# A change to a kernel

A Trainium2 kernel in Tile. Each change is traced through the code before it is run; then its result is given, and at the end why.

## The inputs

From the reference program:

~~~python
D_MODEL = 2048
BATCH = 1
SEQ = 256
DEPTH = 1
N_MIXERS = 2
N_HEADS = 16
HEAD_DIM = D_MODEL // N_HEADS
MOBA_BLOCK = 256
MOBA_TOPK = 3
Q_CHUNK = 64
CONV_WIDTH = 31
N_GROUPS = 4
EXPERTS_PER_GROUP = 8
TOP_K_EXPERTS = 2
D_EXPERT = D_MODEL // 4
LN_EPS = 1e-5
NEG_INF = -1e30
DEEPNORM_ALPHA = (2.0 * DEPTH) ** 0.25
DEEPNORM_BETA = (8.0 * DEPTH) ** -0.25
N_ATTN_LAYERS = (DEPTH + N_MIXERS - 1) // N_MIXERS
N_CONV_LAYERS = DEPTH // N_MIXERS
kernel_name = "hybrid_moba_conformer_hmoe_deepnorm"
_drawn_inputs = setup_inputs
def setup_inputs(seed: int = 0) -> dict:
    key = jax.random.key(seed)
    ks = jax.random.split(key, 24)
    D, F, G, E = D_MODEL, D_EXPERT, N_GROUPS, EXPERTS_PER_GROUP
    f32 = jnp.float32
    nrm = lambda k, shape, s: jax.random.normal(k, shape, f32) * s
    ones_n = lambda k, shape: 1.0 + 0.02 * jax.random.normal(k, shape, f32)
    qkv_scale = jnp.concatenate([jnp.ones((2 * D,), f32), jnp.full((D,), DEEPNORM_BETA, f32)])
    return {
        "x": jax.random.normal(ks[0], (BATCH, SEQ, D), f32),
        "attn_w_qkv": nrm(ks[1], (N_ATTN_LAYERS, D, 3 * D), D ** -0.5) * qkv_scale,
        "attn_w_o": nrm(ks[2], (N_ATTN_LAYERS, D, D), DEEPNORM_BETA * D ** -0.5),
        "conv_w_pw1": nrm(ks[3], (N_CONV_LAYERS, D, 2 * D), D ** -0.5),
        "conv_b_pw1": nrm(ks[4], (N_CONV_LAYERS, 2 * D), 0.02),
        "conv_w_dw": nrm(ks[5], (N_CONV_LAYERS, CONV_WIDTH, D), CONV_WIDTH ** -0.5),
        "conv_b_dw": nrm(ks[6], (N_CONV_LAYERS, D), 0.02),
        "conv_ln_g": ones_n(ks[7], (N_CONV_LAYERS, D)),
        "conv_ln_b": nrm(ks[8], (N_CONV_LAYERS, D), 0.02),
        "conv_w_pw2": nrm(ks[9], (N_CONV_LAYERS, D, D), DEEPNORM_BETA * D ** -0.5),
        "mix_ln_g": ones_n(ks[10], (DEPTH, D)),
        "mix_ln_b": nrm(ks[11], (DEPTH, D), 0.02),
        "moe_w_grp": nrm(ks[12], (DEPTH, D, G), D ** -0.5),
        "moe_b_grp": nrm(ks[13], (DEPTH, G), 0.01),
        "moe_w_rt": nrm(ks[14], (DEPTH, D, G, E), D ** -0.5),
        "moe_b_rt": nrm(ks[15], (DEPTH, G, E), 0.01),
        "moe_w_gate": nrm(ks[16], (DEPTH, G, E, D, F), D ** -0.5),
        "moe_w_up": nrm(ks[17], (DEPTH, G, E, D, F), D ** -0.5),
        "moe_w_down": nrm(ks[18], (DEPTH, G, E, F, D), DEEPNORM_BETA * F ** -0.5),
        "ffn_ln_g": ones_n(ks[19], (DEPTH, D)),
        "ffn_ln_b": nrm(ks[20], (DEPTH, D), 0.02),
    }
def setup_inputs(seed=0):
    import zlib
    import numpy as np
    out = dict(_drawn_inputs(seed))
    spreads = {}
    factors = {'moe_b_grp': 25.932, 'moe_b_rt': 29.125, 'ffn_ln_g': 8.497, 'ffn_ln_b': 8.367}
    for name, (base, spread) in spreads.items():
        noise = np.random.default_rng([zlib.crc32(name.encode()), seed]).standard_normal(out[name].shape)
        drawn = base * np.exp(spread * noise) if base else spread * noise
        out[name] = __import__('jax').numpy.asarray(drawn.astype(out[name].dtype))
    for name, factor in factors.items():
        out[name] = (out[name] * factor).astype(out[name].dtype)
    return out
~~~

## The kernel

This version passes the check below. Parts that the changes do not touch are left out, as marked.

~~~python
from contextlib import ExitStack, nullcontext
import concourse.bass as bass
import concourse.tile as tile
from concourse import mybir
from concourse._compat import with_exitstack
from concourse.masks import make_identity
F32 = mybir.dt.float32
F32R = mybir.dt.float32r
BF16 = mybir.dt.bfloat16
I32 = mybir.dt.int32
AF = mybir.ActivationFunctionType
ALU = mybir.AluOpType
AX = mybir.AxisListType
P = 128
D = 2048
NT = 2
NCH = D // P
GRP = 4
# ... lines 19 to 37 stand in the diff
    def __call__(self):
        self.n += 1
        return self.items[(self.n - 1) % len(self.items)]
@with_exitstack
def hybrid_kernel(ctx: ExitStack, tc: tile.TileContext, x, w_qkv, w_o, ln1_g, ln1_b, w_grp, b_grp,
                  w_rt, b_rt, w_gate, w_up, w_down, ln2_g, ln2_b, out):
    nc = tc.nc
    cst = ctx.enter_context(tc.tile_pool(name="cst", bufs=1))
    big = ctx.enter_context(tc.tile_pool(name="big", bufs=1))
    sm = ctx.enter_context(tc.tile_pool(name="sm", bufs=2))
    pp = ctx.enter_context(tc.tile_pool(name="pp", bufs=1, space=bass.MemoryType.PSUM))
    def slot(i, shape, name, dt=F32):
        return big.tile(shape, dt, name=name, tag=f"s{i}")
    def bank(i, shape, name, dt=F32):
        return pp.tile(shape, dt, name=name, tag=f"b{i}")
    x_v = x[0].rearrange("(tt p) d -> tt p d", p=P)
    xs = [slot(S_X[tt], [P, D], f"xs{tt}") for tt in range(NT)]
    ring1 = Rot(S_RING)
    def load_x(j):
        for tt in range(NT):
            nc.sync.dma_start(out=xs[tt][:, j * 512:(j + 1) * 512], in_=x_v[tt][:, j * 512:(j + 1) * 512])
    def load_w(w, j, col, width, name, pieces=1):
        nch = D // width
        t = slot(ring1(), [P, nch, width], name)
        src = w[0].rearrange("(j c p) n -> j p c n", c=nch, p=P)[j]
# ... lines 63 to 70 left out
    ident = cst.tile([P, P], F32, name="ident")
    make_identity(nc, ident)
    tmp = slot(S_TMP, [P, D], "tmp")
    dist = tmp[:, 0:384]
    wr = tmp[:, 384:960].rearrange("p (c r) -> p c r", c=NCH)
    gw = tmp[:, 960:1536].rearrange("p (c r) -> p c r", c=NCH)
    ones = tmp[:, 1536:1664]
    brow = tmp[0:1, 1664:1664 + NR]
    gbs = tmp[:, 1728:1728 + 2 * NR].rearrange("p (i r) -> p i r", i=2)
    gbn = tmp[:, 1856:1856 + 2 * NCH].rearrange("p (i c) -> p i c", i=2)
    dist_i = sm.tile([P, 384], I32, name="dist_i", tag="pr")
    nc.gpsimd.iota(dist_i[:, 0:128], pattern=[[1, 128]], base=0, channel_multiplier=-1)
    nc.gpsimd.iota(dist_i[:, 128:384], pattern=[[1, 256]], base=-128, channel_multiplier=-1)
    nc.gpsimd.tensor_copy(dist, dist_i)
    nc.gpsimd.affine_select(out=dist[:, 0:128], in_=dist[:, 0:128], pattern=[[-1, 128]],
# ... lines 86 to 100 stand in the diff
    def transpose_x(c2):
        pt = bank(tb(), [P, 2, 256], f"xt{c2}")
        for cc in range(2):
            for tt in range(NT):
                c = 2 * c2 + cc
                nc.tensor.transpose(pt[:, cc, tt * P:(tt + 1) * P], xs[tt][:, c * P:(c + 1) * P], ident)
        i, k = divmod(2 * c2, 8)
        nc.scalar.copy(xh[i][:, k:k + 2, :], pt)
        nc.vector.tensor_sub(xl[i][:, k:k + 2, :], pt, xh[i][:, k:k + 2, :].bitcast(F32))
    ws = Rot(S_WS)
    def split_w(wt, half, name, pieces=1):
        nch, width = wt.shape[1:]
        t = slot(ws(), [P, 2, nch // 2, width], name, F32R)
        src = wt[:, half * nch // 2:(half + 1) * nch // 2, :]
# ... lines 115 to 128 left out
        return tc.manual_schedule(engines={mybir.EngineType.Activation, mybir.EngineType.DVE, mybir.EngineType.PE})
    def project(g):
        qk = slot(S_QK[g % 2], [P, 2, 4, 256], f"qk{g}")
        v = vall[:, g % 2]
        for part in range(3):
            with first_order() if g == part == 0 else nullcontext():
# ... lines 135 to 137 left out
                for j in range(4):
                    wt = first[j] if g == 0 and part == 0 else load_w(w_qkv, j, part * D + g * 512, 512, f"w{g}_{part}_{j}")
                    for half in range(2):
# ... lines 141 to 143 left out
                        for cc in range(2):
                            c = 4 * j + 2 * half + cc
                            i, k = divmod(c, 8)
                            st, sp = c == 0, c == NCH - 1
# ... lines 148 to 166 left out
    def head(g, hh, qk, v):
# ... lines 168 to 171 left out
        pr = sm.tile([P, 384], F32, name=f"pr{h}", tag="pr")
        nc.vector.scalar_tensor_tensor(pr, dist, 2.0 ** (-(h + 1) / 2.0), s, op0=ALU.mult, op1=ALU.add)
        st = sm.tile([P, 3, 2], F32, name=f"st{h}", tag="st")
        for tt in range(NT):
# ... lines 176 to 179 left out
        for tt in range(NT):
# ... lines 181 to 184 left out
        ptv = sm.tile([P, 384], F32, name=f"ptv{h}", tag="ptv")
# ... lines 186 to 193 left out
    for g in range(4):
# ... lines 195 to 197 left out
        if g == 0:
            nc.sync.dma_start(out=wr[:, :, 0:GRP], in_=w_grp[0].rearrange("(c p) g -> p c g", p=P))
            nc.sync.dma_start(out=wr[:, :, GRP:NR], in_=w_rt[0].rearrange("(c p) g e -> p c (g e)", p=P))
            gb16 = cst.tile([NCH, 4, P], F32, name="gb16")
            gbp = cst.tile([P, 2, 4, 4], F32, name="gbp")
# ... lines 203 to 209 left out
            ones_b = cst.tile([P, P], BF16, name="ones_b")
# ... lines 211 to 220 left out
            iota1, desc32 = iotas[:, 0:CAP], iotas[:, CAP:]
            before = cst.tile([P, EPG, EPG], F32, name="before")
# ... lines 223 to 225 left out
            eps_t = cst.tile([P, 1], F32, name="eps_t")
            nc.gpsimd.memset(eps_t, EPS)
        if g == 1:
            gbt = bank(6, [P, 2, NCH], "gbt")
            for i in range(2):
                nc.tensor.transpose(gbt[:, i, :], gb16[:, i, :], ident[:NCH, :NCH])
            nc.vector.tensor_copy(gbn, gbt)
            nc.gpsimd.tensor_mul(gw, wr, gbn[:, 0, :].unsqueeze(2).to_broadcast([P, NCH, NR]))
            nc.gpsimd.tensor_mul(wr, wr, gbn[:, 1, :].unsqueeze(2).to_broadcast([P, NCH, NR]))
            nc.vector.tensor_reduce(gbs[:, 0, :], gw.rearrange("p c e -> p e c"), axis=AX.X, op=ALU.add)
            nc.vector.tensor_reduce(gbs[:, 1, :], wr.rearrange("p c e -> p e c"), axis=AX.X, op=ALU.add)
            gb_ps = bank(7, [P, 2, NR], "gb_ps")
            nc.tensor.matmul(gb_ps[:, 0, :], ones, gbs[:, 0, :], start=True, stop=True)
            nc.tensor.matmul(gb_ps[:, 1, :], ones, gbs[:, 1, :], start=True, stop=False)
# ... lines 240 to 245 stand in the diff
        return cst.tile([P, NT, *shape], dt, name=name)
    mv, rstd, nmr, negmu, lg = t2("mv", 2), t2("rstd"), t2("nmr"), t2("negmu"), t2("lg", NR)
    def moments(tt):
        nc.vector.bn_aggr(mv[:, tt, :], stats[:, tt].rearrange("p n s -> p (n s)"))
        nc.vector.tensor_scalar_mul(negmu[:, tt:tt + 1], mv[:, tt, 0:1], -1.0)
    order = ExitStack()
    blocks = [(0, 512), (512, 512), (1024, 512), (1536, 256), (1792, 256)]
    stats = cst.tile([P, NT, len(blocks), 6], F32, name="stats")
    tb = Rot([4, 5])
    for n, (col, width) in enumerate(blocks):
        ps = [bank(accb(), [P, 512], f"wo{n}_{i}") for i in range(2)]
        nch = D // width
        for j in range(NCH // nch):
# ... lines 259 to 268 left out
        cs = slice(col, col + width)
        final = n == len(blocks) - 1
        if final:
            order.enter_context(tc.manual_schedule(
                engines={mybir.EngineType.DVE, mybir.EngineType.Activation, mybir.EngineType.Pool}))
        for tt in range(NT):
# ... lines 275 to 278 left out
        for c in range(col // P, (col + width) // P, 2):
            rt = sm.tile([P, NT, 2, P], F32, name=f"rts{c}", tag="ptv")
# ... lines 281 to 288 left out
            if final:
                for tt in range(NT):
                    nc.scalar.activation(rstd[:, tt:tt + 1], mv[:, tt, 1:2], AF.Sqrt, bias=eps_t)
                    nc.scalar.copy(rt[:, tt], pts[tt])
            else:
                nc.scalar.copy(rt, pt)
            for tt in range(NT):
                for cc in range(2):
                    nc.tensor.matmul(lps[tt], rt[:, tt, cc], gw[:, c + cc, :], start=c + cc == 0, stop=c + cc == NCH - 1)
    for tt in range(NT):
        i = slice(tt, tt + 1)
        nc.vector.reciprocal(rstd[:, i], rstd[:, i])
        nc.vector.tensor_mul(nmr[:, i], negmu[:, i], rstd[:, i])
# ... lines 302 to 322 stand in the diff
        return a.to_broadcast([P, NT, *shape])
    lgg = lg[:, :, 0:GRP]
    lge = lg[:, :, GRP:NR].rearrange("p t (g e) -> p t g e", g=GRP)
    gm, tg, mx, ohg = t2("gm"), t2("tg", GRP), t2("mx"), t2("ohg", GRP)
    nc.vector.tensor_reduce(gm, lgg, axis=AX.X, op=ALU.max)
    nc.vector.tensor_tensor(tg, lgg, bc(gm, GRP), op=ALU.is_equal)
    nc.vector.tensor_mul(tg, tg, desc32[:, 0:GRP].unsqueeze(1).to_broadcast([P, NT, GRP]))
    nc.vector.tensor_reduce(mx, tg, axis=AX.X, op=ALU.max)
    nc.vector.tensor_tensor(ohg, tg, bc(mx, GRP), op=ALU.is_equal)
    le, rk8, sel8 = t2("le", EPG), t2("rk8", EPG), t2("sel8", EPG)
    pick = sm.tile([P, NT, GRP, EPG], F32, name="pick", tag="pr")
    nc.vector.tensor_mul(pick, lge, bc(ohg, GRP, EPG))
    nc.vector.tensor_reduce(le, pick.rearrange("p t g e -> p t e g"), axis=AX.X, op=ALU.add)
    ge = sm.tile([P, 2, NT, EPG, EPG], F32, name="ge", tag="pr")
    gt, eq = ge[:, 0], ge[:, 1]
    vj = le.unsqueeze(2).to_broadcast([P, NT, EPG, EPG])
    vi = bc(le, EPG, EPG)
    nc.vector.tensor_tensor(eq, vj, vi, op=ALU.is_equal)
    nc.vector.tensor_tensor(gt, vj, vi, op=ALU.is_gt)
    nc.vector.tensor_mul(eq, eq, before.unsqueeze(1).to_broadcast([P, NT, EPG, EPG]))
    nc.vector.tensor_add(gt, gt, eq)
    nc.vector.tensor_reduce(rk8, gt, axis=AX.X, op=ALU.add)
    nc.vector.tensor_scalar(sel8, rk8, 2.0, None, op0=ALU.is_lt)
    sel = t2("sel", GRP, EPG, dt=BF16)
    nc.vector.tensor_mul(sel, bc(ohg, GRP, EPG), sel8.unsqueeze(2).to_broadcast([P, NT, GRP, EPG]))
    selv = sel.rearrange("p t g e -> p t (g e)")
    rps = bank(2, [P, NT + 1, NE], "rps")
    nc.tensor.matmul(rps[:, 0, :], tri_b, selv[:, 0, :], start=True, stop=True)
    nc.tensor.matmul(rps[:, 1, :], ones_b, selv[:, 0, :], start=True, stop=False)
    last_rps = nc.tensor.matmul(rps[:, 1, :], tri_b, selv[:, 1, :], start=False, stop=True)
    rank1 = t2("rank1", NE)
# ... lines 354 to 433 stand in the diff
            c = 4 * n + i
# ... lines 435 to 468 stand in the diff
        nc.vector.tensor_sub(le0, le, bc(mx, EPG))
        nc.vector.tensor_sub(eg, lgg, bc(gm, GRP))
        nc.scalar.activation(le0, le0, AF.Exp)
        nc.scalar.activation(eg, eg, AF.Exp)
        nc.vector.tensor_mul(le0, le0, sel8)
        nc.vector.tensor_reduce(es, le0, axis=AX.X, op=ALU.add)
        nc.vector.tensor_reduce(den, eg, axis=AX.X, op=ALU.add)
        nc.vector.tensor_mul(den, den, es)
        nc.vector.reciprocal(den, den)
# ... lines 478 to 512 stand in the diff
                                skip_runtime_bounds_check_because="512 choices in passes of 64 leave at most 7")
        with tc.For_i(0, n_pass, 1, iteration_sync="staggered"):
            pk = sm.tile([P, 4, NE], F32, name="pk", tag="ptv")
            pi = sm.tile([P, 2], F32, name="pi", tag="gs")
            pe = sm.tile([P, 1], I32, name="pe", tag="st")
            nc.vector.scalar_tensor_tensor(pk[:, 0], left, 0.0, desc32, op0=ALU.is_gt, op1=ALU.mult)
            nc.vector.tensor_reduce(pi[:, 0:1], pk[:, 0], axis=AX.X, op=ALU.max)
            nc.vector.tensor_scalar(pk[:, 1], desc32, pi[:, 0:1], None, op0=ALU.is_equal)
            nc.vector.tensor_scalar(pi[:, 1:2], pi[:, 0:1], -1.0, float(NE), op0=ALU.mult, op1=ALU.add)
            nc.vector.tensor_copy(pe, pi[:, 1:2])
            nc.vector.scalar_tensor_tensor(left, pk[:, 1], -float(CAP), left, op0=ALU.mult, op1=ALU.add)
            sg = sm.tile([P, 2, NT], F32, name="sg", tag="st")
            for tt in range(NT):
                nc.vector.tensor_mul(pk[:, 2], rank2[:, tt], pk[:, 1])
                nc.vector.tensor_reduce(sg[:, 0, tt:tt + 1], pk[:, 2], axis=AX.X, op=ALU.add)
# ... lines 528 to 622 stand in the diff
                                               accum_out=sums[:, tt, n:n + 1])
                nc.vector.tensor_scalar_mul(st[:, 1:2], sums[:, tt, n:n + 1], 1.0 / width)
                nc.scalar.activation(cb[:, 0:width], xs[tt][:, cs], AF.Square, scale=-1.0, bias=st[:, 1:2], accum_out=st[:, 2:3])
            else:
                i = 2 * n - ACT_STATS
                nc.vector.tensor_add(xs[tt][:, cs], xs[tt][:, cs], cb[:, 0:width])
                nc.vector.bn_stats(stats2[:, tt, i:i + 2].rearrange("p a s -> p (a s)"), xs[tt][:, cs])
    for n in range(len(blocks)):
        last_down(n)
        if n == 0:
            for i in range(ACT_STATS):
                nc.gpsimd.memset(stats2[:, :, i, 0], float(blocks[i][1]))
            nc.scalar.activation(warm, ht[:, 0, 0:1], AF.Sqrt, scale=0.0)
# ... lines 636 to 638 left out
    def part(tt, n):
        cs = slice(n * 512, (n + 1) * 512)
        return xs[tt][:, cs], g2[:, cs], b2[:, cs]
    def centre(tt, n):
        t, g_, _ = part(tt, n)
        nc.vector.scalar_tensor_tensor(t, t, mv[:, tt, 0:1], g_, op0=ALU.subtract, op1=ALU.mult)
    def scale(tt, n):
        t, _, b_ = part(tt, n)
        nc.vector.scalar_tensor_tensor(t, t, rstd[:, tt:tt + 1], b_, op0=ALU.mult, op1=ALU.add)
        store(tt, n)
    def gain(tt, n):
        t, g_, _ = part(tt, n)
        nc.scalar.activation(t, t, AF.Identity, scale=rstd[:, tt:tt + 1], bias=nmr[:, tt:tt + 1])
        nc.gpsimd.tensor_mul(t, t, g_)
    def shift(tt, n):
        t, _, b_ = part(tt, n)
        nc.vector.tensor_add(t, t, b_)
# ... lines 656 to 683 stand in the diff
def kernel(**inputs):
    import numpy as _np
    import concourse.bacc as _bacc
    import concourse.tile as _tile
    from concourse import mybir as _mybir
    from concourse.bass_utils import run_bass_kernel_spmd as _run
    nc = _bacc.Bacc("TRN2", target_bir_lowering=False, num_devices=1)
    arrays, args = {}, []
    for name in _INS:
        a = _np.ascontiguousarray(inputs[name])
        arrays[f"in_{name}_dram"] = a
        args.append(nc.dram_tensor(f"in_{name}_dram", a.shape, _mybir.dt.from_np(a.dtype), kind="ExternalInput").ap())
    for i, (shape, dtype) in enumerate(_OUTS):
        dt = _mybir.dt.from_np(_np.dtype(dtype))
        args.append(nc.dram_tensor(f"out_{i}_dram", shape, dt, kind="ExternalOutput").ap())
# ... lines 699 to 703 left out
~~~

## The check

Each version is built for the chip and then run in the instruction-level simulator with its race detector on. The run must end, and the outputs must be finite and agree with the reference within bounds. A version can fail by a data race, a semaphore race, a deadlock, NaN or inf, wrong values, a read of memory that it has not written, or a refusal by the build. The simulator fills memory that was never written with NaN and refuses most reads of bytes that still belong to an earlier tile. Tile gives a tile its slot at its first write; tiles of one tag take their slots in the order in which the code first writes them, while other ready work may be reordered; a deadlock over slots is found when the kernel is built.

## Change 1, to the kernel above

~~~diff
--- before.py
+++ after.py
@@ -19,19 +19,20 @@
 EPG = 8
 NE = GRP * EPG
 NR = GRP + NE
-NQ = NE // 4
+NP = NE // 2
 CAP = 64
 ACT_STATS = 4
-WARM1 = (54, 8)
-LAST_BEFORE = 1
+WARM1 = (108, 16)
+LOOP_AFTER = 2
+LOOP_SLOTS = 4
 MIX = ((1, 2, 3), (2, 3))
 ALPHA = 2.0 ** 0.25
 EPS = 1e-5
 SCALE = P ** -0.5
 S_X, S_XH, S_XL, S_OH, S_OL, S_QK, S_WS = (0, 1), (2, 3), (4, 5), (6, 7), (8, 9), (10, 11), (12, 13, 14)
 S_TMP, S_V, S_RING = 15, 23, tuple(range(16, 23))
-S_XNH, S_XNL, S_XG, S_O2, S_YS = S_XH, S_XL, S_OH, 12, 14
-S_RING2_EARLY, S_RING2_LATE = (10, 11, 23), (8, 9, 13, 15)
+S_XN, S_XG, S_YS = S_OH, 12, 13
+S_EARLY, S_LATE = S_XH + S_XL + S_QK + (S_V,), S_OL + (14, S_TMP)
 class Rot:
     def __init__(self, items):
         self.items, self.n = list(items), 0
@@ -86,15 +87,16 @@
                             compare_op=ALU.is_ge, fill=-1e31, base=0, channel_multiplier=1)
     nc.gpsimd.affine_select(out=dist[:, 128:384], in_=dist[:, 128:384], pattern=[[-1, 256]],
                             compare_op=ALU.is_ge, fill=-1e31, base=128, channel_multiplier=1)
-    zero = tmp[:, 1920:2048].bitcast(BF16)
-    nc.vector.memset(tmp[:, 1920:2048], 0.0)
+    zeros = cst.tile([P, P // 2], F32, name="zeros")
+    nc.vector.memset(zeros, 0.0)
+    zero = zeros.bitcast(BF16)
     def keep_warm(n, b, a):
         t = bank(b, [P, a.shape[1]], f"idle{b}")
         for i in range(n):
             nc.tensor.matmul(t, a[:, 0:P], a, start=i == 0, stop=i == n - 1)
-    keep_warm(18, 0, zero)
+    keep_warm(36, 0, zero)
     warm = cst.tile([P, 1], F32, name="warm")
-    nc.scalar.activation(warm, tmp[:, 1920:1921], AF.Exp)
+    nc.scalar.activation(warm, zeros[:, 0:1], AF.Exp)
     xh = [slot(s, [P, 8, 256], f"xh{i}", F32R) for i, s in enumerate(S_XH)]
     xl = [slot(s, [P, 8, 256], f"xl{i}", F32R) for i, s in enumerate(S_XL)]
     tb = Rot([4, 5, 6, 7])
@@ -240,6 +242,7 @@
             nc.tensor.matmul(gb_ps[:, 1, :], ones[0:1, :], brow, start=False, stop=True)
             gb_bc = cst.tile([P, 2, NR], F32, name="gb_bc")
             nc.vector.tensor_copy(gb_bc, gb_ps)
+            nc.gpsimd.tensor_scalar_mul(gb16[:, 1, :], gb16[:, 1, :], ALPHA)
     nc.scalar.activation(warm, last_st[:, 1, 0:1], AF.Sqrt)
     lps = [bank(6 + tt, [P, NR], f"lps{tt}") for tt in range(NT)]
     def t2(name, *shape, dt=F32):
@@ -302,21 +305,46 @@
         nc.vector.scalar_tensor_tensor(lg[:, tt], gb_bc[:, 0], negmu[:, i], lps[tt], op0=ALU.mult, op1=ALU.add)
         nc.vector.scalar_tensor_tensor(lg[:, tt], lg[:, tt], rstd[:, i], gb_bc[:, 1], op0=ALU.mult, op1=ALU.add)
     keep_warm(WARM1[0], 0, zero)
-    xnh = [slot(s, [P, 4, 4, P], f"xnh{tt}", F32R) for tt, s in enumerate(S_XNH)]
-    xnl = [slot(s, [P, 4, 4, P], f"xnl{tt}", F32R) for tt, s in enumerate(S_XNL)]
-    def halves(n):
-        return [(xs[tt][:, n * 512:(n + 1) * 512], xnh[tt][:, n], xnl[tt][:, n]) for tt in range(NT)]
-    def normalise(n):
-        for tt, (t, high, _) in enumerate(halves(n)):
-            nc.scalar.activation(t, t, AF.Identity, scale=rstd[:, tt:tt + 1], bias=nmr[:, tt:tt + 1])
-            nc.scalar.copy(high, t.rearrange("p (a c) -> p c a", c=4))
-    def rest(n, eng):
-        for t, high, low in halves(n):
-            eng.tensor_sub(low, t.rearrange("p (a c) -> p c a", c=4), high.bitcast(F32))
-    normalise(0)
-    rest(0, nc.gpsimd)
-    normalise(1)
-    rest(1, nc.gpsimd)
+    wg_v = w_gate[0].rearrange("g e (j p c) f -> (g e) j p c f", j=4, c=4)
+    wu_v = w_up[0].rearrange("g e (j p c) f -> (g e) j p c f", j=4, c=4)
+    wd_v = w_down[0].rearrange("g e (k p) d -> (g e) k p d", p=P)
+    wdc_v = w_down[0].rearrange("g e (k p) d -> (g e) p k d", p=P)
+    done = (48 + sum(NCH * w // D for _, w in blocks)) % len(S_RING)
+    ring2 = Rot(S_EARLY + S_RING[done:] + S_RING[:done] + S_LATE)
+    n_ring = len(ring2.items)
+    pieces = []
+    for pr in range(NP):
+        for e in (2 * pr, 2 * pr + 1):
+            for j in range(4):
+                pieces += [(("g", e, j), [wg_v[e, j]]), (("u", e, j), [wu_v[e, j]])]
+        if pr < NP - 1:
+            for k in range(4):
+                pieces += [(("d", e, k), [wd_v[e, k]]) for e in (2 * pr, 2 * pr + 1)]
+    pieces += [(("v", 2, 0), None), (("v", 3, 0), None)]
+    for n, (col, width) in enumerate(blocks):
+        srcs = [wdc_v[e][:, :, col:col + width] for e in (NE - 2, NE - 1)]
+        pieces += [(("l", n, i), [src]) for i, src in enumerate(srcs)] if width == 512 else [(("l", n, 0), srcs)]
+    held, n_used = {}, 0
+    def load(srcs, name, i=None):
+        shape = [P, D] if srcs is None else list(srcs[0].shape) if len(srcs) == 1 else [P, len(srcs), *srcs[0].shape[1:]]
+        t = slot(ring2() if i is None else i, shape, name)
+        for k, src in enumerate(srcs or []):
+            nc.sync.dma_start(out=t if len(srcs) == 1 else t[:, k], in_=src)
+        return t
+    def advance(room=None):
+        while len(held) < len(pieces) and len(held) - n_used < (room or n_ring):
+            key, srcs = pieces[len(held)]
+            held[key] = load(srcs, "w{}{}_{}".format(*key))
+    def used(n, room=None):
+        nonlocal n_used
+        n_used += n
+        advance(room)
+    advance()
+    xn = [slot(s, [P, 4, 4, P], f"xn{tt}") for tt, s in enumerate(S_XN)]
+    for n in range(4):
+        for tt in range(NT):
+            nc.scalar.activation(xn[tt][:, n], xs[tt][:, n * 512:(n + 1) * 512].rearrange("p (a c) -> p c a", c=4),
+                                 AF.Identity, scale=rstd[:, tt:tt + 1], bias=nmr[:, tt:tt + 1])
     def bc(a, *shape):
         while len(a.shape) < len(shape) + 2:
             a = a.unsqueeze(len(a.shape))
@@ -354,80 +382,87 @@
     with tc.issue_after(last_rps.ins):
         keep_warm(WARM1[1], 0, zero)
     nc.vector.scalar_tensor_tensor(rank1, rps[:, 0:NT], 1.0, selv, op0=ALU.add, op1=ALU.mult)
-    o2all = slot(S_O2, [P, 2, NT, 4, 2, CAP], "o2all", F32R)
-    def onehots(q, dups=range(2)):
-        o2 = o2all[:, q % 2]
-        for dup in dups:
+    def onehots(p):
+        o2 = sm.tile([P, NT, 2, CAP], F32, name=f"o2_{p}", tag="o2")
+        for tt in range(NT):
+            nc.vector.tensor_tensor(o2[:, tt], iota1.unsqueeze(1).to_broadcast([P, 2, CAP]),
+                                    rank1[:, tt, 2 * p:2 * p + 2].unsqueeze(2).to_broadcast([P, 2, CAP]), op=ALU.is_equal)
+        return o2
+    left = cst.tile([P, NE], F32, name="left")
+    more = cst.tile([P, NE], F32, name="more")
+    passes = cst.tile([P, 1], F32, name="passes")
+    passes_i = cst.tile([P, 1], I32, name="passes_i")
+    rank2 = t2("rank2", NE)
+    def count_passes():
+        nc.vector.tensor_scalar_add(left, rps[:, 2, :], -float(CAP))
+        nc.vector.tensor_scalar(more, left, 0.0, None, op0=ALU.is_gt)
+        for i in range(1, NT * P // CAP - 1):
+            nc.vector.scalar_tensor_tensor(more, left, float(i * CAP), more, op0=ALU.is_gt, op1=ALU.add)
+        nc.vector.tensor_reduce(passes, more, axis=AX.X, op=ALU.add)
+        nc.vector.tensor_copy(passes_i, passes)
+        nc.vector.tensor_scalar_add(rank2, rank1, -float(CAP))
+    sides = (slice(0, CAP), slice(CAP, P))
+    gub, mb, yb = Rot([0, 1]), Rot([2, 3]), (4, 5, 6, 7)
+    def gather(c2, xg, o2, name):
+        m = o2.shape[2] * CAP
+        pg = bank(mb(), [P, 2, m], f"pg{name}_{c2}")
+        for cc in range(2):
+            n, c = divmod(2 * c2 + cc, 4)
             for tt in range(NT):
-                nc.vector.tensor_tensor(o2[:, tt, :, dup], iota1.unsqueeze(1).to_broadcast([P, 4, CAP]),
-                                        rank1[:, tt, 4 * q:4 * q + 4].unsqueeze(2).to_broadcast([P, 4, CAP]), op=ALU.is_equal)
-        return o2
-    wg_v = w_gate[0].rearrange("g e (j p c) f -> (g e) j p c f", j=4, c=4)
-    wu_v = w_up[0].rearrange("g e (j p c) f -> (g e) j p c f", j=4, c=4)
-    wd_v = w_down[0].rearrange("g e (k p) d -> (g e) k p d", p=P)
-    wdc_v = w_down[0].rearrange("g e (k p) d -> (g e) p k d", p=P)
-    gub, gab, cob = Rot([0, 1]), Rot([4, 5]), Rot([6, 7])
-    n_wo = sum(NCH * w // D for _, w in blocks)
-    done = (48 + n_wo) % len(S_RING)
-    ring2 = Rot(S_RING2_EARLY + S_RING[done:] + S_RING[:done] + S_RING2_LATE)
-    def load(src, name, ring=None):
-        t = slot((ring or ring2)(), list(src.shape), name)
-        nc.sync.dma_start(out=t, in_=src)
-        return t
-    def gather(j, xg, o2, ne, name):
-        for c2 in range(2 * j, 2 * j + 2):
-            pg = bank(gab(), [P, 2, ne, CAP], f"pg{name}_{c2}")
-            for cc in range(2):
-                n, c = divmod(2 * c2 + cc, 4)
-                for tt in range(NT):
-                    rhs = o2[:, tt, 0:ne, 0, :]
-                    nc.tensor.matmul(pg[:, cc], xnh[tt][:, n, c, :], rhs, start=tt == 0, stop=False)
-                    nc.tensor.matmul(pg[:, cc], xnl[tt][:, n, c, :], rhs, start=False, stop=tt == 1)
-            for cc in range(2):
-                n, c = divmod(2 * c2 + cc, 4)
-                g_, b_ = gbp[:, 0, n, c:c + 1], gbp[:, 1, n, c:c + 1]
-                if c2 % 2:
-                    nc.vector.tensor_scalar(xg(n, c), pg[:, cc], g_, b_, op0=ALU.mult, op1=ALU.add)
-                else:
-                    nc.scalar.activation(xg(n, c), pg[:, cc], AF.Identity, scale=g_, bias=b_)
-    def slots_of(e, ei, o2, gates, ot=None, rows=slice(0, P)):
-        m = bank(gab(), [P, 512], f"m{e}")
-        dup = [o2[:, tt, ei].rearrange("p a s -> p (a s)").bitcast(F32) for tt in range(NT)]
-        for tt in range(NT):
-            nc.tensor.transpose(m[:, tt * P:(tt + 1) * P], dup[tt], ident)
-        for tt in range(NT):
-            nc.tensor.matmul(m[:, 256:257], dup[tt], gates[:, tt], start=tt == 0, stop=tt == 1)
-        if ot is None:
-            ot = sm.tile([P, 256], F32R, name=f"ot{e}", tag="pr")
-        gs = sm.tile([P, 1], F32, name=f"gs{e}", tag="gs")
-        nc.scalar.copy(ot[rows], m[rows, 0:256])
-        nc.vector.tensor_copy(gs, m[:, 256:257])
+                nc.tensor.matmul(pg[:, cc], xn[tt][:, n, c, :], o2[:, tt].rearrange("p e s -> p (e s)"),
+                                 start=tt == 0, stop=tt == 1)
+        for cc in range(2):
+            n, c = divmod(2 * c2 + cc, 4)
+            g_, b_ = gbp[:, 0, n, c:c + 1], gbp[:, 1, n, c:c + 1]
+            to = xg[:, 2 * c2 + cc].rearrange("p e s -> p (e s)")
+            if c2 % 2:
+                nc.vector.tensor_scalar(to, pg[:, cc], g_, b_, op0=ALU.mult, op1=ALU.add)
+            else:
+                nc.scalar.activation(to, pg[:, cc], AF.Identity, scale=g_, bias=b_)
+    def slots_of(name, o2, gates):
+        m = bank(mb(), [P, 512], f"m{name}")
+        ne = o2.shape[2]
+        rows = ne * CAP
+        flat = [o2[:, tt].rearrange("p e s -> p (e s)") for tt in range(NT)]
+        for tt in range(NT):
+            nc.tensor.transpose(m[0:rows, tt * P:(tt + 1) * P], flat[tt], ident)
+        for tt in range(NT):
+            nc.tensor.matmul(m[0:rows, 256:256 + ne], flat[tt], gates[:, tt], start=tt == 0, stop=tt == 1)
+        ot = sm.tile([P, 256], F32R, name=f"ot{name}", tag="pr")
+        gs = sm.tile([P, 1], F32, name=f"gs{name}", tag="gs")
+        nc.scalar.copy(ot[0:rows], m[0:rows, 0:256])
+        for i in range(ne):
+            nc.vector.tensor_copy(gs[sides[i]], m[sides[i], 256 + i:257 + i])
         return ot, gs
-    def gate_up(e, j, gu, xg, srcs, ring=None):
-        wg, wu = [load(srcs[i][j], f"w{e}_{i}_{j}", ring) for i in range(2)]
+    def gate_up(gu, side, xg, j, wg, wu):
         for c in range(4):
             st, sp = j == 0 and c == 0, j == 3 and c == 3
-            nc.tensor.matmul(gu[0:CAP], xg(j, c), wg[:, c, :], start=st, stop=sp, skip_group_check=True)
-            nc.tensor.matmul(gu[CAP:P], xg(j, c), wu[:, c, :], start=st, stop=sp, skip_group_check=True)
-    def hidden(e, gu, gs, ht=None):
-        hs = sm.tile([P, 512], F32, name=f"hs{e}", tag="ptv")
-        nc.scalar.activation(hs[CAP:P], gu[0:CAP], AF.Silu)
-        nc.vector.scalar_tensor_tensor(hs[CAP:P], hs[CAP:P], gs[CAP:P], gu[CAP:P], op0=ALU.mult, op1=ALU.mult)
-        hp = bank(gab(), [P, 4, CAP], f"hp{e}")
+            for w, to in ((wg, sides[1 - side]), (wu, sides[side])):
+                nc.tensor.matmul(gu[to], xg(4 * j + c), w[:, c, :], start=st, stop=sp, skip_group_check=True)
+    def hidden(gu, side, gs, hs):
+        own, other = sides[side], sides[1 - side]
+        nc.scalar.activation(hs[own], gu[other], AF.Silu)
+        nc.vector.scalar_tensor_tensor(hs[own], hs[own], gs[own], gu[own], op0=ALU.mult, op1=ALU.mult)
+    def transpose_hidden(hs, name, rows=P):
+        hp = bank(mb(), [P, 4, rows], f"hp{name}")
         for k in range(4):
-            nc.tensor.transpose(hp[:, k, :], hs[CAP:P, k * P:(k + 1) * P], ident[CAP:P, CAP:P])
-        if ht is None:
-            ht = sm.tile([P, 4, CAP], F32, name=f"ht{e}", tag="ht")
+            nc.tensor.transpose(hp[:, k, :], hs[0:rows, k * P:(k + 1) * P], ident[0:rows, 0:rows])
+        ht = sm.tile([P, 4, rows], F32, name=f"ht{name}", tag="ptv")
         nc.scalar.copy(ht, hp)
         return ht
-    def add_rows(e, ot, yh, yl, half, col, width, banks=cob):
-        lo = CAP * half
-        for tt in range(NT):
-            cb = bank(banks(), [P, 512], f"cb{e}_{col}_{tt}")
-            lhs = ot[lo:lo + CAP, tt * P:(tt + 1) * P]
-            nc.tensor.matmul(cb[:, 0:width], lhs, yh[lo:lo + CAP], start=True, stop=False)
-            nc.tensor.matmul(cb[:, 0:width], lhs, yl[lo:lo + CAP], start=False, stop=True)
-            nc.vector.tensor_add(xs[tt][:, col:col + width], xs[tt][:, col:col + width], cb[:, 0:width])
+    def split_rows(y, ys, width=512, rows=P):
+        nc.scalar.copy(ys[0:rows, 0, 0:width], y[0:rows, 0:width])
+        nc.vector.tensor_sub(ys[0:rows, 1, 0:width], y[0:rows, 0:width], ys[0:rows, 0, 0:width].bitcast(F32))
+    def scatter(cb, ot, ys, tt, width=512, rows=P):
+        lhs = ot[0:rows, tt * P:(tt + 1) * P]
+        nc.tensor.matmul(cb[:, 0:width], lhs, ys[0:rows, 0, 0:width], start=True, stop=False)
+        nc.tensor.matmul(cb[:, 0:width], lhs, ys[0:rows, 1, 0:width], start=False, stop=True)
+    def add_rows(name, n, ot, ys, rows=P):
+        for tt in range(NT):
+            cb = bank(yb[(2 * n + tt) % 4], [P, 512], f"cb{name}_{n}_{tt}")
+            scatter(cb, ot, ys, tt, rows=rows)
+            t = xs[tt][:, n * 512:(n + 1) * 512]
+            nc.vector.tensor_add(t, t, cb)
     def rows_of(vec, n, b, name):
         t = bank(b, [P, 512], name)
         for i in range(4):
@@ -435,34 +470,15 @@
             nc.tensor.matmul(t[:, i * P:(i + 1) * P], ident[0:NCH, c:c + 1].to_broadcast([NCH, P]), gb16[:, vec, :],
                              start=True, stop=True)
         return t
-    def residual(after):
-        with tc.issue_after(after):
-            for n in range(4):
-                cs = slice(n * 512, (n + 1) * 512)
-                g_ = rows_of(0, n, cob(), f"g1_{n}")
-                b_ = rows_of(1, n, cob(), f"b1_{n}")
-                for tt in range(NT):
-                    nc.vector.scalar_tensor_tensor(xs[tt][:, cs], xs[tt][:, cs], ALPHA, g_, op0=ALU.mult, op1=ALU.mult)
-                    nc.vector.scalar_tensor_tensor(xs[tt][:, cs], b_, ALPHA, xs[tt][:, cs], op0=ALU.mult, op1=ALU.add)
-    def down(e, ht, ot, srcs, ring=None):
-        y = [bank(2 + i, [P, 512], f"y{e}_{i}") for i in range(2)]
-        for k in range(4):
-            wd = load(srcs[2][k], f"wd{e}_{k}", Rot([S_YS]) if e == 0 and k == 3 else ring)
-            for n in (0, 2, 1, 3):
-                lo = CAP * (n // 2)
-                last = nc.tensor.matmul(y[n % 2][lo:lo + CAP], ht[:, k, :], wd[:, n * 512:(n + 1) * 512],
-                                 start=k == 0, stop=k == 3, skip_group_check=True)
-        if e == 0:
-            residual(last.ins)
-        ys = slot(S_YS, [P, 2, 2, 512], f"ys{e}", F32R)
-        for i in range(2):
-            nc.scalar.copy(ys[:, 0, i], y[i])
-            nc.vector.tensor_sub(ys[:, 1, i], y[i], ys[:, 0, i].bitcast(F32))
-        for n in (0, 2, 1, 3):
-            add_rows(e, ot, ys[:, 0, n % 2], ys[:, 1, n % 2], n // 2, n * 512, 512)
-    def new_xg(q):
-        t = [slot(s, [P, 8, 4, CAP], f"xg{q}_{i}") for i, s in enumerate(S_XG)]
-        return t, lambda n, c: t[n // 2][:, 4 * (n % 2) + c]
+    arstd = t2("arstd")
+    def residual(n):
+        cs = slice(n * 512, (n + 1) * 512)
+        g_ = rows_of(0, n, yb[(2 * n) % 4], f"g1_{n}")
+        b_ = rows_of(1, n, yb[(2 * n + 1) % 4], f"b1_{n}")
+        for tt in range(NT):
+            i = slice(tt, tt + 1)
+            nc.vector.scalar_tensor_tensor(xs[tt][:, cs], xs[tt][:, cs], negmu[:, i], g_, op0=ALU.add, op1=ALU.mult)
+            nc.vector.scalar_tensor_tensor(xs[tt][:, cs], xs[tt][:, cs], arstd[:, i], b_, op0=ALU.mult, op1=ALU.add)
     def gates():
         le0, eg, es, den = t2("le0", EPG), t2("eg", GRP), t2("es"), t2("den")
         nc.vector.tensor_reduce(mx, le, axis=AX.X, op=ALU.max)
@@ -478,35 +494,8 @@
         nc.vector.tensor_mul(le0, le0, bc(den, EPG))
         gate = t2("gate", GRP, EPG)
         nc.vector.tensor_mul(gate, bc(ohg, GRP, EPG), le0.unsqueeze(2).to_broadcast([P, NT, GRP, EPG]))
+        nc.vector.tensor_scalar_mul(arstd, rstd, ALPHA)
         return gate.rearrange("p t g e -> p t (g e)")
-    o2 = onehots(0, (0,))
-    xgt, xg_all = new_xg(0)
-    gu0 = bank(gub(), [P, 512], "gu0")
-    for j in range(4):
-        gather(j, xg_all, o2, 4, 0)
-        gate_up(0, j, gu0, lambda n, c: xg_all(n, c)[:, 0], (wg_v[0], wu_v[0], wd_v[0]))
-        if j < 2:
-            normalise(j + 2)
-            rest(j + 2, nc.vector)
-        if j == 0:
-            onehots(0, (1,))
-        if j == 1:
-            gatef = gates()
-    order.close()
-    for tt in range(NT):
-        nc.tensor.matmul(rps[:, 2, :], ones_b, selv[:, tt, :], start=tt == 0, stop=tt == 1)
-    left = cst.tile([P, NE], F32, name="left")
-    more = cst.tile([P, NE], F32, name="more")
-    passes = cst.tile([P, 1], F32, name="passes")
-    passes_i = cst.tile([P, 1], I32, name="passes_i")
-    rank2 = t2("rank2", NE)
-    nc.vector.tensor_scalar_add(left, rps[:, 2, :], -float(CAP))
-    nc.vector.tensor_scalar(more, left, 0.0, None, op0=ALU.is_gt)
-    for i in range(1, NT * P // CAP - 1):
-        nc.vector.scalar_tensor_tensor(more, left, float(i * CAP), more, op0=ALU.is_gt, op1=ALU.add)
-    nc.vector.tensor_reduce(passes, more, axis=AX.X, op=ALU.add)
-    nc.vector.tensor_copy(passes_i, passes)
-    nc.vector.tensor_scalar_add(rank2, rank1, -float(CAP))
     def further_passes(free):
         ring = Rot(free[1:])
         n_pass = nc.values_load(passes_i[0:1, 0:1], min_val=0, max_val=8,
@@ -528,95 +517,114 @@
                 nc.vector.tensor_mul(pk[:, 3], gatef[:, tt], pk[:, 1])
                 nc.vector.tensor_reduce(sg[:, 1, tt:tt + 1], pk[:, 3], axis=AX.X, op=ALU.add)
                 nc.vector.scalar_tensor_tensor(rank2[:, tt], pk[:, 1], -float(CAP), rank2[:, tt], op0=ALU.mult, op1=ALU.add)
-            o2x = o2all[:, NQ % 2]
-            for dup in range(2):
-                for tt in range(NT):
-                    nc.vector.tensor_scalar(o2x[:, tt, 0, dup], iota1, sg[:, 0, tt:tt + 1], None, op0=ALU.is_equal)
+            o2x = sm.tile([P, NT, 1, CAP], F32, name="o2x", tag="o2")
+            for tt in range(NT):
+                nc.vector.tensor_scalar(o2x[:, tt, 0], iota1, sg[:, 0, tt:tt + 1], None, op0=ALU.is_equal)
             er = nc.sync.value_load(pe[0:1, 0:1], min_val=0, max_val=NE - 1)
             one = bass.ds(er, 1)
-            held = slot(free[0], [P, D], "held")
-            xgx = held[:, 0:1024].rearrange("p (n c s) -> p n c s", n=4, c=4)
-            htx = held[:, 1024:1280].rearrange("p (k s) -> p k s", k=4)
-            srcs = ([wg_v[one, j].rearrange("o p c f -> p (o c) f") for j in range(4)],
-                    [wu_v[one, j].rearrange("o p c f -> p (o c) f") for j in range(4)],
-                    [wd_v[one, k].rearrange("o p d -> p (o d)") for k in range(4)])
-            ot, gs = slots_of("x", 0, o2x, sg[:, 1, :].unsqueeze(2))
+            spare = slot(free[0], [P, D], "spare")
+            xgx = spare[:, 0:1024].rearrange("p (n e s) -> p n e s", n=NCH, e=1)
+            ysx = spare[:, 1024:2048].rearrange("p (a c) -> p a c", a=2).bitcast(F32R)
+            ot, gs = slots_of("x", o2x, sg[:, 1, :].unsqueeze(2))
             gu = bank(gub(), [P, 512], "gux")
+            hs = sm.tile([P, 512], F32, name="hsx", tag="ptv")
+            for c2 in range(8):
+                gather(c2, xgx, o2x, "x")
             for j in range(4):
-                gather(j, lambda n, c: xgx[:, n, c].unsqueeze(1), o2x, 1, "x")
-                gate_up("x", j, gu, lambda n, c: xgx[:, n, c], srcs, ring)
-            down("x", hidden("x", gu, gs, htx), ot, srcs, ring)
-    hts = []
-    for e in range(NE):
-        q, ei = divmod(e, 4)
-        srcs = (wg_v[e], wu_v[e], wd_v[e])
-        if e:
-            gu0 = bank(gub(), [P, 512], f"gu{e}")
-            if e == NE - 2:
-                g2, b2 = (slot(ring2(), [P, D], name) for name in ("g2", "b2"))
-                ring2 = Rot([ring2() for _ in ring2.items[2:]])
+                wg, wu = [load([v[one, j].rearrange("o p c f -> p (o c) f")], f"x{i}_{j}", ring())
+                          for i, v in enumerate((wg_v, wu_v))]
+                gate_up(gu, 0, lambda c: xgx[:, c, 0], j, wg, wu)
+            hidden(gu, 0, gs, hs)
+            ht = transpose_hidden(hs, "x", CAP)
+            y = [bank(yb[n], [P, 512], f"yx_{n}") for n in range(4)]
+            for k in range(4):
+                wd = load([wd_v[one, k].rearrange("o p d -> p (o d)")], f"xd_{k}", ring())
                 for n in range(4):
-                    for vec, t in ((2, g2), (3, b2)):
-                        nc.scalar.copy(t[:, n * 512:(n + 1) * 512], rows_of(vec, n, gab(), f"r2_{n}_{vec}"))
+                    nc.tensor.matmul(y[n][0:CAP], ht[:, k, :], wd[:, n * 512:(n + 1) * 512], start=k == 0, stop=k == 3,
+                                     skip_group_check=True)
+            for n in range(4):
+                split_rows(y[n], ysx, rows=CAP)
+                add_rows("x", n, ot, ysx, CAP)
+    ys_all = slot(S_YS, [P, 2, 2, 512], "ys_all", F32R)
+    o2 = onehots(0)
+    xg = slot(S_XG, [P, NCH, 2, CAP], "xg0")
+    for c2 in range(8):
+        gather(c2, xg, o2, 0)
+    gatef = gates()
+    for tt in range(NT):
+        nc.tensor.matmul(rps[:, 2, :], ones_b, selv[:, tt, :], start=tt == 0, stop=tt == 1)
+    count_passes()
+    order.enter_context(tc.manual_schedule(engines={mybir.EngineType.PE, mybir.EngineType.SP}))
+    rest = None
+    for p in range(NP):
+        gu = [bank(gub(), [P, 512], f"gu{p}_{i}") for i in range(2)]
+        hs = sm.tile([P, 512], F32, name=f"hs{p}", tag="ptv")
+        for side in range(2):
+            e = 2 * p + side
             for j in range(4):
-                gate_up(e, j, gu0, lambda n, c: xg_all(n, c)[:, ei], srcs)
-        if e == NE - 1:
-            last_wd = []
-            def load_last(col, width):
-                if width == 512:
-                    last_wd.append([load(wdc_v[i][:, :, col:col + width], f"wd{i}_{col}") for i in (e - 1, e)])
-                else:
-                    t = slot(ring2(), [P, 2, 4, width], f"wd{col}")
-                    last_wd.append([t[:, 0], t[:, 1]])
-                    for i in range(2):
-                        nc.sync.dma_start(out=t[:, i], in_=wdc_v[e - 1 + i][:, :, col:col + width])
-            for col, width in blocks[:LAST_BEFORE]:
-                load_last(col, width)
-            further_passes([ring2() for _ in range(4)])
-            for col, width in blocks[LAST_BEFORE:]:
-                load_last(col, width)
-        if e < NE - 2:
-            ot, gs = slots_of(e, ei, o2, gatef[:, :, e:e + 1])
+                gate_up(gu[side], side, lambda c: xg[:, c, side], j, held["g", e, j], held["u", e, j])
+                used(2, n_ring - (LOOP_SLOTS if p == LOOP_AFTER else 0))
+                if p == 0 and side == 0:
+                    residual(j)
+                if side == 0 and rest is not None:
+                    rest(j)
+                if p == NP - 1 and side == 1:
+                    for vec in (2, 3):
+                        nc.scalar.copy(held["v", vec, 0][:, j * 512:(j + 1) * 512], rows_of(vec, j, yb[vec], f"r2_{j}_{vec}"))
+            if side == 0:
+                ot, gs = slots_of(p, o2, gatef[:, :, 2 * p:2 * p + 2])
+            hidden(gu[side], side, gs, hs)
+        if p + 1 < NP:
+            o2 = onehots(p + 1)
+            xg = slot(S_XG, [P, NCH, 2, CAP], f"xg{p + 1}")
+            for c2 in range(8):
+                gather(c2, xg, o2, p + 1)
+                if c2 == 5:
+                    ht = transpose_hidden(hs, p)
         else:
-            if e == NE - 2:
-                ot = sm.tile([P, 256], F32R, name="ot_last", tag="pr")
-            lo = CAP * (e - NE + 2)
-            _, gs = slots_of(e, ei, o2, gatef[:, :, e:e + 1], ot, slice(lo, lo + CAP))
-        ht = hidden(e, gu0, gs)
-        if ei == 2 and q + 1 < NQ:
-            o2_next = onehots(q + 1)
-        if ei == 3 and q + 1 < NQ:
-            o2 = o2_next
-            xgt, xg_all = new_xg(q + 1)
-            for j in range(4):
-                gather(j, xg_all, o2, 4, q + 1)
-        if e < NE - 2:
-            down(e, ht, ot, srcs)
-        else:
-            hts.append(ht)
+            ht = transpose_hidden(hs, p)
+        if p == NP - 1:
+            break
+        y = [bank(yb[n], [P, 512], f"y{p}_{n}") for n in range(4)]
+        for k in range(4):
+            for n in range(4):
+                for side in range(2):
+                    nc.tensor.matmul(y[n][sides[side]], ht[:, k, sides[side]], held["d", 2 * p + side, k][:, n * 512:(n + 1) * 512],
+                                     start=k == 0, stop=k == 3, skip_group_check=True)
+            used(2, n_ring - (LOOP_SLOTS if p == LOOP_AFTER else 0))
+        def rest(n, p=p, y=y, ot=ot):
+            ys = ys_all[:, n % 2]
+            split_rows(y[n], ys)
+            add_rows(p, n, ot, ys)
+        if p == LOOP_AFTER:
+            for n in range(4):
+                rest(n)
+            rest = None
+            further_passes([ring2() for _ in range(LOOP_SLOTS)])
+            ring2.n -= LOOP_SLOTS
+            advance()
     out_v = out[0].rearrange("(tt p) d -> tt p d", p=P)
     stats2 = stats.rearrange("p t n (h s) -> p t (n h) s", h=2)[:, :, 0:10 - ACT_STATS]
     sums = stats[:, :, 4, 0:4]
-    yb, last_cob, lys = Rot([2, 3]), Rot([6, 7, 0, 1]), []
+    g2, b2 = held["v", 2, 0], held["v", 3, 0]
+    last_y, last_cob, lys = Rot([4, 5]), Rot([6, 7, 0, 1]), []
     def last_down(n):
         col, width = blocks[n]
-        y = bank(yb(), [P, 512], f"y{e}_{n}")
+        y = bank(last_y(), [P, 512], f"y{p}_{n}")
+        wd = [held["l", n, i] for i in range(2)] if width == 512 else [held["l", n, 0][:, i] for i in range(2)]
         for k in range(4):
             for i in range(2):
-                nc.tensor.matmul(y[CAP * i:CAP * i + CAP, 0:width], hts[i][:, k, :], last_wd[n][i][:, k, :], start=k == 0,
+                nc.tensor.matmul(y[sides[i], 0:width], ht[:, k, sides[i]], wd[i][:, k, :], start=k == 0,
                                  stop=k == 3, skip_group_check=True)
-        ys = slot((S_XNH + S_XNL)[n % 4], [P, 2, 512], f"ys{e}_{n}", F32R)
-        nc.scalar.copy(ys[:, 0, 0:width], y[:, 0:width])
-        nc.vector.tensor_sub(ys[:, 1, 0:width], y[:, 0:width], ys[:, 0, 0:width].bitcast(F32))
+        ys = slot((*S_XN, S_XG, S_YS)[n % 4], [P, 2, 512], f"ys{p}_{n}", F32R)
+        split_rows(y, ys, width)
         lys.append(ys)
     def last_add(n):
         col, width = blocks[n]
         cs, ys = slice(col, col + width), lys[n]
         for tt in range(NT):
-            cb = bank(last_cob(), [P, 512], f"cb{e}_{col}_{tt}")
-            lhs = ot[:, tt * P:(tt + 1) * P]
-            nc.tensor.matmul(cb[:, 0:width], lhs, ys[:, 0, 0:width], start=True, stop=False)
-            nc.tensor.matmul(cb[:, 0:width], lhs, ys[:, 1, 0:width], start=False, stop=True)
+            cb = bank(last_cob(), [P, 512], f"cb{p}_{col}_{tt}")
+            scatter(cb, ot, ys, tt, width)
             if n < ACT_STATS:
                 st = stats2[:, tt, n]
                 nc.vector.scalar_tensor_tensor(xs[tt][:, cs], cb[:, 0:width], 1.0, xs[tt][:, cs], op0=ALU.mult, op1=ALU.add,
@@ -656,28 +664,28 @@
         store(tt, n)
     def store(tt, n):
         nc.sync.dma_start(out=out_v[tt][:, n * 512:(n + 1) * 512], in_=xs[tt][:, n * 512:(n + 1) * 512])
-    with tc.manual_schedule(engines={mybir.EngineType.DVE, mybir.EngineType.Activation, mybir.EngineType.Pool}):
-        for tt in range(NT):
-            nc.vector.bn_aggr(mv[:, tt, :], stats2[:, tt].rearrange("p n s -> p (n s)"))
-            nc.scalar.activation(rstd[:, tt:tt + 1], mv[:, tt, 1:2], AF.Sqrt, bias=eps_t)
-        centre(0, 0)
-        for tt in range(NT):
-            i = slice(tt, tt + 1)
-            nc.vector.reciprocal(rstd[:, i], rstd[:, i])
-            nc.vector.scalar_tensor_tensor(nmr[:, i], mv[:, tt, 0:1], -1.0, rstd[:, i], op0=ALU.mult, op1=ALU.mult)
-        for tt in range(NT):
-            for n in MIX[tt]:
-                gain(tt, n)
-        scale(0, 0)
-        todo = [(tt, n) for tt in range(NT) for n in MIX[tt]]
-        for tt in range(NT):
-            for n in [n for n in range(tt == 0, 4) if n not in MIX[tt]]:
-                centre(tt, n)
-                scale(tt, n)
-                if todo:
-                    shift(*todo.pop(0))
-        for tt, n in todo:
-            shift(tt, n)
+    for tt in range(NT):
+        nc.vector.bn_aggr(mv[:, tt, :], stats2[:, tt].rearrange("p n s -> p (n s)"))
+        nc.scalar.activation(rstd[:, tt:tt + 1], mv[:, tt, 1:2], AF.Sqrt, bias=eps_t)
+    centre(0, 0)
+    for tt in range(NT):
+        i = slice(tt, tt + 1)
+        nc.vector.reciprocal(rstd[:, i], rstd[:, i])
+        nc.vector.scalar_tensor_tensor(nmr[:, i], mv[:, tt, 0:1], -1.0, rstd[:, i], op0=ALU.mult, op1=ALU.mult)
+    for tt in range(NT):
+        for n in MIX[tt]:
+            gain(tt, n)
+    scale(0, 0)
+    todo = [(tt, n) for tt in range(NT) for n in MIX[tt]]
+    for tt in range(NT):
+        for n in [n for n in range(tt == 0, 4) if n not in MIX[tt]]:
+            centre(tt, n)
+            scale(tt, n)
+            if todo:
+                shift(*todo.pop(0))
+    for tt, n in todo:
+        shift(tt, n)
+    order.close()
 _INS = ['x', 'attn_w_qkv', 'attn_w_o', 'mix_ln_g', 'mix_ln_b', 'moe_w_grp', 'moe_b_grp', 'moe_w_rt', 'moe_b_rt',
         'moe_w_gate', 'moe_w_up', 'moe_w_down', 'ffn_ln_g', 'ffn_ln_b']
 _OUTS = [((1, 256, 2048), 'float32')]
~~~

### Trace

**Step 1. Hunks in order.**
- Constants: NP = 16, WARM1 (108, 16), LOOP_AFTER 2, LOOP_SLOTS 4, new slot groups.
- `zeros` [P,64] F32 in `cst` replaces the tail of `tmp`; warm-up counts double.
- `gb16[:, 1, :]` is scaled by ALPHA on Pool.
- The high/low split of the normalised rows becomes one F32 `xn` in slots 6, 7. An 18-slot ring, a `pieces` list, `held` and `advance` are new.
- `onehots` moves to tag "o2". `gather`, `slots_of`, `gate_up`, `hidden` and `scatter` work on expert pairs, with banks `gub` 0,1, `mb` 2,3 and `yb` 4 to 7.
- `residual(n)` uses `negmu` and `arstd`, and `gates` writes `arstd`.
- `order.close()` after the gates goes. `further_passes` is rewritten and now runs after pair 2.
- Main loop over 16 pairs, under `manual_schedule` of PE and SP.
- Last down and tail take new slots and banks; `order.close()` stands at the very end.

**Step 2. Zero operand.** `zeros.bitcast(BF16)` has 128 columns, so `a[:, 0:P]` and `a` are both [P,128]. `nc.vector.memset(zeros, 0.0)` fills all of it before the first use. Slot 15 is no longer needed for warm-up, and may pass to a weight once `gw` has been read by the `lps` matmuls. These come before `advance()` in the code.

**Step 3. Ring length and first loads.** S_EARLY has 4 + 2 + 1 = 7 slots, S_RING 7, S_LATE 8, 9, 14, 15, which is 18 in all. Slots 6, 7 (`xn`), 12 (`xg`) and 13 (`ys_all`) are outside it. The first `advance()` names 18 pieces, indices 0 to 17. Could a load's slot belong to a piece still needed? Piece 18 reuses piece 0's slot, and is created only after `used(2)` following the matmuls of pieces 0 and 1. A middle pair consumes 16 gate/up pieces in (e, j, g/u) order, then 8 down pieces in (k, e) order, as the list holds them. That closes.

**Step 4. Slots for the loop.** During pair 2 the room is 14. In flight goes 18, 16, 14, 12 and then refills to 14, where it stays. Four ring positions are therefore free at `further_passes([ring2() for _ in range(LOOP_SLOTS)])`, and `ring2.n -= LOOP_SLOTS` restores the position.

**Step 5. End of the piece list.** There are 15·24 + 16 + 2 + 8 = 386 pieces. At pair 15, side 1, j = 0, `n_used` is 370 after `used`, so all 386 keys exist. The "v" keys are indices 376 and 377, and no later piece wraps to their slots. Their first write is the scalar copy, and all four 512-column parts are written.

**Step 6. Pair arithmetic.** `gate_up` on side 0 sends gate to rows 64:128 and up to 0:64. `hidden` reads `gu[other]` and multiplies by `gs[own]` and `gu[own]`, which match. In `slots_of` the 128×2 product gives each side its own gate through column `256 + i`. The two halves of `gu` and `y` are in different quadrants, so per the Trainium skill's "PSUM — Partial Sum Buffer" page one group's `first_mm` leaves the other's bits alone.

**Step 7. Residual.** (xs − mean)·g, then times ALPHA·rstd, plus ALPHA·b from the scaled `gb16` row 1. This equals ALPHA·(LN(x)). The lines that fill `gbp` are left out; whether they read `gb16` before the Pool scaling cannot be seen, although the `gbt` transposes stand earlier in the g == 1 block.

**Step 8. Tag "o2".** It has two slots. At the loop `o2_3` is live and `o2x` takes `o2_2`'s place, whose readers are pair 2's gather and `slots_of`. The "ptv" tag alternates `hs`, `ht`; `ht0`'s readers precede `ht1`. No block here.

**Step 9. Bank 2.** `rps = bank(2, [P, NT + 1, NE], "rps")` is unchanged and takes tag b2, of which `pp` has one buffer. Its accessors are the three rank matmuls, the DVE read into `rank1`, then `nc.tensor.matmul(rps[:, 2, :], ones_b, ...)` and finally `nc.vector.tensor_scalar_add(left, rps[:, 2, :], -float(CAP))` in `count_passes`. Between them now stand the eight gathers of pair 0, with `pg = bank(mb(), ...)` and `mb = Rot([2, 3])`. `mb` has not been called before, so c2 = 0 takes bank 2, c2 = 1 bank 3, and so on in turn. In the old code the gathers used `gab`, banks 4 and 5, and bank 2 was not wanted again before `left` had been computed.

The tile `pg0_0` cannot be written until `rps` is released, and the release comes after all accessors, the read in `count_passes` included.

**Step 10. Can reordering save it?** PE is not under manual order at this point: the second `order.enter_context` comes later. So PE may run the `rps[:, 2, :]` matmuls first, and the odd gathers through bank 3. The odd gathers are evacuated by `nc.vector.tensor_scalar`, so DVE passes all four of them. DVE then meets `gates()`, since the manual order over DVE, Activation and Pool was entered in the `final` block and its `order.close()` has gone from the place after the gates.

In `gates()`, `nc.vector.tensor_mul(le0, le0, sel8)` needs `nc.scalar.activation(le0, le0, AF.Exp)`. Activation is also in manual order. Its earlier instruction is the evacuation for c2 = 0, `nc.scalar.activation(to, pg[:, cc], AF.Identity, ...)`, which reads `pg0_0` in bank 2.

**Step 11. The chain, written out.**
1. ACT evacuation of `pg0_0` waits for PE's gather 0.
2. PE's gather 0 waits for the release of `rps`.
3. The release waits for DVE's `tensor_scalar_add(left, rps[:, 2, :], ...)`.
4. On DVE that stands behind `tensor_mul(le0, le0, sel8)`.
5. That waits for ACT's Exp.
6. In ACT's order Exp stands behind the evacuation of `pg0_0`.

The chain returns to its start. Could the manual order be absent? The context lines show it entered when n is 4, and no printed line closes it before the end. Moving PE instructions changes none of the six links. The cycle is there on every schedule of PE.

**Step 12. Remaining places.** After the loop, the `ys` slots 6, 7, 12, 13 of the last block have had their last readers: `xn` at pair 14's gather, `xg15` in `gate_up`, `ys_all` in `rest`. The fifth block reuses slot 6, and the interleaving with `last_add` is on left-out lines. Space grows by about 256 B plus small tiles, while the "ht" tag's 2 KiB gives way to an equal "o2".

**Step 13. Weighing.** The arithmetic, the ring and the tags hold up. The bank 2 cycle among `rps`, `pg0_0`, the ordered Exp and `count_passes` is certain from printed lines, and is met while slots are being allotted. The forecast is a deadlock found when the kernel is built. The remaining doubt is whether a left-out line closes `order` earlier.

Verdict before the run: it deadlocks (chance of passing: 12 in 100).

### Result

The version deadlocked.

~~~text
DeadlockException: Deadlock detected!
Tile wd0_1_4060 (needed by I-4061, InstDMACopy from kernel.py::332) is waiting for a slot of tag 's2' of pool 'big' (bufs=1); all of that tag's slots are held by wg0_0_3860.
Tile pg0_0_3964 (needed by I-3965, InstMatmult from kernel.py::412) is waiting for a slot of tag 'b2' of pool 'pp' (bufs=1); all of that tag's slots are held by rps_3930.
If the tiles on a line above must be live at the same time, raise bufs= for their tag or give some of them another tag.
  line 707, in kernel: with _tile.TileContext(nc) as tc:
~~~

## Trying a fix

Steps 9 to 11 found this: pg0_0_3964 waits for 'b2', held by rps_3930; wd0_1_4060 waits behind wg0_0_3860 for 's2'. The same slip stands in add_rows: with n = 1, cb takes bank 7 before y[3] is split; that split rewrites ys_all[:, 1], still being scattered.

~~~diff
--- before.py
+++ after.py
@@ -460,5 +460,5 @@
     def add_rows(name, n, ot, ys, rows=P):
         for tt in range(NT):
-            cb = bank(yb[(2 * n + tt) % 4], [P, 512], f"cb{name}_{n}_{tt}")
+            cb = bank(mb(), [P, 512], f"cb{name}_{n}_{tt}")
             scatter(cb, ot, ys, tt, rows=rows)
             t = xs[tt][:, n * 512:(n + 1) * 512]
@@ -549,10 +549,10 @@
     o2 = onehots(0)
     xg = slot(S_XG, [P, NCH, 2, CAP], "xg0")
+    for tt in range(NT):
+        nc.tensor.matmul(rps[:, 2, :], ones_b, selv[:, tt, :], start=tt == 0, stop=tt == 1)
+    count_passes()
     for c2 in range(8):
         gather(c2, xg, o2, 0)
     gatef = gates()
-    for tt in range(NT):
-        nc.tensor.matmul(rps[:, 2, :], ones_b, selv[:, tt, :], start=tt == 0, stop=tt == 1)
-    count_passes()
     order.enter_context(tc.manual_schedule(engines={mybir.EngineType.PE, mybir.EngineType.SP}))
     rest = None
~~~

With count_passes ahead of the gathers, every reader of rps precedes pg0_0. The cb tiles now rotate through banks 2 and 3, where m, pg and hp are each read out before the next use, so banks 4 to 7 keep y until its split, in the loop too. No space is added. The doubt left is the nested manual order around For_i and the left-out lines. Chance of passing: 77 in 100.

The patched version was refused by the build.

~~~text
DOES NOT COMPILE: [INTERNAL_ERROR] [NCC_INLA001] Unhandled exception with message: === BIR verification failed ===
Reason: Instruction output is consumed by FP32r matmult I-5120 but is not rounded to FP32r
Instruction: I-4981
Opcode: Activation
Instruction Source: (Activation: I-4981)Source Kernel "kernel:"File "kernel.py",line 421
Output index: 0
Argument AP:
Access Pattern: [[2048,128],[1,64]]
Offset: 0
Memory Location: {spare_4964}@SB<0,129856>(128x8192)#Internal DebugInfo: <spare_4964||[128, 2048]>
~~~

### A second try, on top of the first

The first try's fault is gone: no deadlock is reported, and the build now refuses something it had hidden. Output 0 of Activation I-4981, kernel.py line 421, covers 64 elements at offset 0 of spare_4964, a plain F32 write; FP32r matmult I-5120 is named as its consumer. The change gives the tile spare two types: xgx, columns 0 to 1023, which gather fills as F32, and ysx, columns 1024 to 2047, bitcast to F32R and read by scatter. The byte ranges are disjoint, so the verifier likely joins writer and reader by memory location. The repair must keep F32R rows out of spare. ys_all is an F32R tile written only by split_rows; every rest call of pair 2 precedes the loop, so ys_all[:, 0] serves without new space. No other printed tile mixes the two so.

~~~diff
--- before.py
+++ after.py
@@ -525,5 +525,5 @@
             spare = slot(free[0], [P, D], "spare")
             xgx = spare[:, 0:1024].rearrange("p (n e s) -> p n e s", n=NCH, e=1)
-            ysx = spare[:, 1024:2048].rearrange("p (a c) -> p a c", a=2).bitcast(F32R)
+            ysx = ys_all[:, 0]
             ot, gs = slots_of("x", o2x, sg[:, 1, :].unsqueeze(2))
             gu = bank(gub(), [P, 512], "gux")
~~~

spare then holds only xgx, read by plain F32 matmuls, and scatter reads rows that split_rows rounds into an F32R tile. ys_all[:, 0] has the same [P, 2, 512] shape; in the loop each split follows the preceding scatters, and pair 3 rewrites it later. Slot 13 is outside the ring, and no space is added. The remaining risk is that the simulator now runs the whole kernel for the first time, with the loop under manual order. Chance of passing: 80 in 100.

The patched version passed the check.

The run confirms the three hunks together; none was tried alone, and the version was not run on a chip. Steps 9 to 11 found only the wait on `b2`. The wait on `s2` follows from it: the matmuls that free `wg0_0` read `xg`, which the gathers fill. The patch cures both slot faults for the check; the `ys_all` hunk removes a mixed tile whose byte ranges were already disjoint, so that hunk only quiets the verifier and mends no wrong value. It gives up `count_passes` behind the first gathers and the four-bank spread of `cb`. "must keep F32R rows out of spare" is too strong: moving `xgx` instead would also separate them.

## Why change 1 failed

The deciding rule, from the task's statement of Tile and from the deadlock message, is that a one-buffer tag passes on only when every access to its holder is ordered ahead. Before the change, the gathers used `gab`, banks 4 and 5, and `order.close()` came before `left`.

The same rule decides `add_rows`. Formerly `y` lay in banks 2 and 3 and `cb` took `cob`, banks 6 and 7, so a `cb` tile never waited for an unsplit `y`. The change put both on banks 4 to 7. In `rest(1)` this closes a cycle through the reuse of `ys_all[:, 1]`, whatever the order of DVE. With DVE in program order a cycle closes already in `rest(0)`: `cb0_0_1` in bank 5 waits for the split of `y[1]`, and DVE reaches its part of that split only after it has added `cb0_0_1`.

The build's refusal gives a second rule: an Activation output that an FP32r matmul consumes has to be rounded to FP32r. The message names a write of `xgx`, while `scatter` reads the other bytes of `spare`; that the verifier joins the two by tile is inferred, and the pass agrees with it. Before the change `held` carried only F32 rows, and `down` put its `ys` in a separate F32R tile.

On a chip. The build stops while the instructions are being ordered, so no program exists and nothing reaches a chip.

The trace in hindsight. The cause of the first deadlock was reached; steps 9 to 11 decided it, and 386 pieces, 370 used and room 14 recount correctly. Step 13 is false: "the ring and the tags hold up". Tags `b5` to `b7` do not. `rest(1)` puts `cb0_1_1` in bank 7, held by `y[3]`, and the split that frees `y[3]` rewrites `ys_all[:, 1]`, which the scatter into `cb0_1_1` still has to read. Step 12 missed this, and the loop repeats it with `ysx`. The patched version mends both, though no run showed this deadlock by itself. No step looked at `spare`, where F32 and F32R rows shared a tile; the first try's run brought that out. The doubt in step 13 about an unseen earlier close is made unlikely by the message, since without the open order DVE could have read `rps` early. Steps 7 and 12 leaned on left-out lines; the pass bears them out only for this check.

To carry over. When a change moves tiles to other tags or lengthens a manual order, list for each tag the holder's last access, and check that neither an ordered engine nor a reused buffer lets it happen only after work that needs the next tile of that tag.
